# A change to a kernel

A Trainium2 kernel in raw Bass. Each change is traced through the code before it is run; then its result is given, and at the end why.

## The inputs

From the reference program:

~~~python
D_MODEL = 1024
BATCH = 1
SEQ = 4096
DEPTH = 1
D_MIX = D_MODEL
POOL_WIDTH = D_MIX // 2
RWKV_WIDTH = D_MIX - POOL_WIDTH
POOL_WINDOWS = (2, 4, 8, 16)
POOL_GROUPS = len(POOL_WINDOWS)
POOL_GROUP_DIM = POOL_WIDTH // POOL_GROUPS
RWKV_HEAD_DIM = 64
RWKV_HEADS = RWKV_WIDTH // RWKV_HEAD_DIM
DECAY_LORA = 64
ICLR_LORA = 64
GN_EPS = 64e-5
NORM_EPS = 1e-6
OFF_POOL_V = 0
OFF_POOL_G = OFF_POOL_V + POOL_WIDTH
OFF_R = OFF_POOL_G + POOL_WIDTH
OFF_K = OFF_R + RWKV_WIDTH
OFF_V = OFF_K + RWKV_WIDTH
OFF_WD = OFF_V + RWKV_WIDTH
OFF_AD = OFF_WD + DECAY_LORA
OFF_RG = OFF_AD + ICLR_LORA
D_IN_PROJ = OFF_RG + RWKV_WIDTH
SHIFT_COLS = OFF_RG - OFF_R
kernel_name = "hymba_pool_rwkv7_hybrid"
_drawn_inputs = setup_inputs
def setup_inputs(seed: int = 0) -> dict:
    key = jax.random.key(seed)
    ks = jax.random.split(key, 24)
    f = jnp.float32
    L = DEPTH
    nrm = lambda k, shp, sc: jax.random.normal(k, shp, f) * sc
    return {
        "x": jax.random.normal(ks[0], (BATCH, SEQ, D_MODEL), f),
        "c": jax.random.normal(ks[1], (BATCH, D_MODEL), f),
        "w_ada": nrm(ks[2], (L, D_MODEL, 3 * D_MODEL), D_MODEL ** -0.5),
        "b_ada": nrm(ks[3], (L, 3 * D_MODEL), 0.01),
        "norm_gain": 1.0 + nrm(ks[4], (L, D_MODEL), 0.05),
        "w_in": nrm(ks[5], (L, D_MODEL, D_IN_PROJ), D_MODEL ** -0.5),
        "pool_w": nrm(ks[6], (L, POOL_GROUPS, POOL_GROUP_DIM, POOL_GROUP_DIM), POOL_GROUP_DIM ** -0.5),
        "pool_scale": 1.0 + nrm(ks[7], (L, POOL_WIDTH), 0.1),
        "mu": jax.random.uniform(ks[8], (L, SHIFT_COLS), f),
        "w0": jax.random.uniform(ks[9], (L, RWKV_WIDTH), f, minval=-6.0, maxval=1.0),
        "w_lora_up": nrm(ks[10], (L, DECAY_LORA, RWKV_WIDTH), 0.1 * DECAY_LORA ** -0.5),
        "a0": nrm(ks[11], (L, RWKV_WIDTH), 0.1),
        "a_lora_up": nrm(ks[12], (L, ICLR_LORA, RWKV_WIDTH), 0.1 * ICLR_LORA ** -0.5),
        "k_k": 0.85 + nrm(ks[13], (L, RWKV_WIDTH), 0.05),
        "k_a": 1.0 + nrm(ks[14], (L, RWKV_WIDTH), 0.05),
        "r_k": nrm(ks[15], (L, RWKV_HEADS, RWKV_HEAD_DIM), 0.1),
        "lnx_w": 1.0 + nrm(ks[16], (L, RWKV_WIDTH), 0.05),
        "lnx_b": nrm(ks[17], (L, RWKV_WIDTH), 0.01),
        "w_out": nrm(ks[18], (L, D_MIX, D_MODEL), D_MIX ** -0.5),
        "final_gain": 1.0 + nrm(ks[19], (D_MODEL,), 0.05),
    }
def setup_inputs(seed=0):
    import zlib
    import numpy as np
    out = dict(_drawn_inputs(seed))
    spreads = {}
    factors = {'b_ada': 4.5, 'w_lora_up': 8.0, 'a0': 3.273, 'lnx_w': 3.616, 'lnx_b': 27.007}
    for name, (base, spread) in spreads.items():
        noise = np.random.default_rng([zlib.crc32(name.encode()), seed]).standard_normal(out[name].shape)
        drawn = base * np.exp(spread * noise) if base else spread * noise
        out[name] = __import__('jax').numpy.asarray(drawn.astype(out[name].dtype))
    for name, factor in factors.items():
        out[name] = (out[name] * factor).astype(out[name].dtype)
    return out
~~~

## The kernel

This version passes the check below. Parts that the changes do not touch are left out, as marked.

~~~python
from contextlib import ExitStack
import math
import concourse.bass as bass
from concourse import mybir
F32 = mybir.dt.float32
BF16 = mybir.dt.bfloat16
ALU = mybir.AluOpType
ACT = mybir.ActivationFunctionType
AX = mybir.AxisListType
P = 128
D = 1024
KT = D // P
SEQ = 4096
POOLW = 512
PT = POOLW // P
RW = 512
NP = RW // P
HD = 64
LORA = 64
WIN = (2, 4, 8, 16)
HALO = 15
# ... lines 22 to 24 left out
DECAY = math.exp(-0.5)
T1 = 512
N1 = SEQ // T1
J1 = T1 // P
TH = T1 // 2
KH = KT // 2
T2 = 128
N2 = SEQ // T2
C = 64
NC = T2 // C
MIX = 13
# ... lines 36 to 50 left out
    def __init__(self, sem, per, start=0):
        self.sem, self.per, self.start = sem, per, start
    def at(self, n, k):
        return n * self.per + (self.start + k)
class Steps:
    def __init__(self, eng, own):
        self.eng, self.own = eng, own
    def block(self, n):
        self.n, self.count = n, {}
    def __call__(self, ins, signal=None, hold=True):
        s = signal or self.own
        self.count[s] = self.count.get(s, 0) + 1
        ins.then_inc(s.sem, 1)
        if hold:
            self.eng.wait_ge(s.sem, s.at(self.n, self.count[s]))
    def wait(self, signal, k, back=0):
        self.eng.wait_ge(signal.sem, signal.at(self.n, k - back * signal.per))
# ... lines 68 to 71 left out
def rows_of(view, n):
    if isinstance(n, int):
        return view[n]
    part = view[bass.ds(n, 1)]
    return part.rearrange("a p d -> (a p) d") if len(part.shape) == 3 else part.rearrange("a p j d -> (a p) j d")
def let_through(eng, gate):
    eng.sem_inc(gate, 1)
def loop(eng, start, end, step=1):
    return eng.bass.Fori(start, end, step, engines=bass.OrderedEngineSet([eng.engine]), hint_back_edge=True)
def wide(v):
    return v.unsqueeze(2).broadcast_to([P, NP, T2])
def chunks(t):
    return t.rearrange("p a (c t) -> p a c t", t=C)
def half(e):
    return slice(HD * e, HD * e + HD)
def build(nc, A, out):
    h1 = nc.dram_tensor("h1_dram", (SEQ, D), F32, kind="Internal").ap()
    xt = nc.dram_tensor("xt_dram", (N2, P, KT, T2), F32, kind="Internal").ap()
    ctx = ExitStack()
    with ctx:
        def sb(name, shape, dt=F32, stack=ctx):
            return stack.enter_context(nc.sbuf_tensor(name, shape, dt))
        def sem(name, stack=ctx):
            return stack.enter_context(nc.semaphore(name))
        banks = [ctx.enter_context(nc.psum_tensor(f"banks{b}", [P, n, 512], F32)) for b, n in ((0, 2), (2, 2), (4, 1), (5, 2), (7, 1))]
        bank = [t[:, i] for t, n in zip(banks, (2, 2, 1, 2, 1)) for i in range(n)]
# ... lines 98 to 110 left out
        ones = sb("ones", [P, HD])
# ... lines 112 to 119 left out
        omu = sb("omu", [P, MIX])
        negv = sb("negv", [P, 2, NP])
        oka = sb("oka", [P, NP])
        eps = sb("eps", [P, 3])
# ... lines 124 to 130 stand in the diff
        def w2_tile(k, t):
            group, q = w2_group(t)
            return group[:, k, q * P:(q + 1) * P]
        w2_in = [sem(f"w2_in{t0}") for t0, _, _ in W2]
# ... lines 135 to 139 left out
        mm_ps1, sum_ready1, diff_ready1, h_ready1, yc_ready1 = (Signal(sem(n), k) for n, k in (
# ... lines 141 to 143 left out
        def first_pass():
# ... lines 145 to 147 left out
            raw_u_in = [sem(f"raw_u_in{k}", st) for k in range(0, KT, 2)]
# ... lines 149 to 162 left out
            part = [fgain[:, i * TH:(i + 1) * TH] for i in range(3)]
            inv_cnt = rows[:, 0:PT * 16].rearrange("p (g t) -> p g t", g=PT)
            stat = rows[:, PT * 16:PT * 16 + 3 * J1].rearrange("p (a j) -> p a j", a=3)
            xT = sb("xT", [P, KT, T1], stack=tiles)
# ... lines 167 to 182 left out
            xT_ps = Signal(sem("xT_ps", st), KT)
            xT_ready = Signal(sem("xT_ready", st), KT)
# ... lines 185 to 339 left out
                def project(n, first=False, late=None):
                    for g in range(PT):
                        project_pair(n, g, first, late)
# ... lines 343 to 618 left out
            def vector(dve, meanwhile):
# ... lines 620 to 664 left out
                link(nc.vector.tensor_scalar(omu[:, :], v("mu", 0, MIX), -1.0, 1.0, ALU.mult, ALU.add))
                link(nc.vector.tensor_scalar(negv[:, 0, :], v("w0", 0, NP), -1.0, None, ALU.mult))
                link(nc.vector.tensor_scalar(negv[:, 1, :], v("a0", 0, NP), -1.0, None, ALU.mult))
                link(nc.vector.tensor_scalar(oka[:, :], v("k_a", 0, NP), -1.0, 1.0, ALU.mult, ALU.add))
# ... lines 669 to 715 left out
                def differences(n, g, first=False):
# ... lines 717 to 728 left out
                    nc.vector.scalar_tensor_tensor(out=gc[:, g, lo:], in0=w[:, HALO + lo:], scalar=1.0 / WIN[g], in1=u[:, g, HALO + lo:],
                                                   op0=ALU.mult, op1=ALU.subtract).then_inc(diff_ready.sem, 1)
                def mixed(n, first=False):
# ... lines 732 to 734 left out
                    if not first:
                        s.wait(out_ps, 2 * J1, back=1)
                    for b in range(2):
                        of = slice(2 * b, 2 * b + 2)
                        nc.vector.tensor_tensor(yc[:, of, :], gc[:, of, :], gate[:, of, :], ALU.mult).then_inc(yc_ready.sem, 1)
                def residual(n, i):
# ... lines 741 to 746 left out
                    nc.vector.tensor_tensor(xr[:, j, o], bank[BANK_OUT[h]][:, :], xr[:, j, o], ALU.add).then_inc(h_ready.sem, 1)
# ... lines 748 to 808 left out
        def second_pass():
            st = ctx
            def new(name, shape, dt=F32):
                return sb(name, shape, dt, stack=st)
# ... lines 813 to 832 stand in the diff
            LA = [new(f"LA{e}", [P, NP, NC, 2, C]) for e in range(2)]
            SV = [new(f"SV{e}", [P, NP, HD]) for e in range(2)]
            AI = new("AI", [P, 2, NC, 2, 2, HD])
            WL = new("WL", [P, 2, NC, 2, HD])
            bonus = [new("bonus0", [P, NP, T2])]
# ... lines 838 to 843 left out
            LX = new("LX", [P, 2, NC, 2, 2, HD])
# ... lines 845 to 850 left out
            xT_loaded = [sem(f"xT_loaded{j}", st) for j in range(2)]
            h_loaded, stored = sem("h_loaded", st), sem("stored", st)
            wo2_ready, zero_ready, zero_link, set_link = (
                sem("wo2_ready", st), sem("zero_ready", st), sem("zero_link", st), sem("set_link", st))
# ... lines 855 to 858 left out
            pool_own = signal("pool2_own", NC)
            act_own = signal("act2_own", 1)
# ... lines 861 to 871 stand in the diff
            lora_ps = signal("lora_ps", 2)
            e_ready = signal("e_ready", 2 * NP)
            clamp_ready = signal("clamp_ready", 2)
# ... lines 875 to 882 stand in the diff
            rn_ready = signal("rn_ready", 1)
            rk_ready = signal("rk_ready", 1)
            bonus_ps = signal("bonus_ps", 1)
            lhs_ready = signal("lhs_ready", 1)
# ... lines 887 to 896 left out
            bk_ready = signal("bk_ready", 1)
# ... lines 898 to 926 left out
            out_ready = signal("out_ready", 1)
# ... lines 928 to 936 stand in the diff
            def each_block(eng, run):
# ... lines 938 to 944 left out
            def sync(sp):
                def load_xT(n, par, first=False):
# ... lines 947 to 953 stand in the diff
                    sp.dma_start(rows_of(out_t, n), hr[:, :]).then_inc(stored, 16)
                    sp.wait_ge(stored, n * 16 + 16)
                def run(n, first, ahead, par):
# ... lines 957 to 961 left out
                    sp.dma_start(hr[:, :], rows_of(h1_t, n)).then_inc(h_loaded, 16)
# ... lines 963 to 970 left out
            def tensor(pe):
                s = Steps(pe, None)
                nx = Steps(pe, None)
                pv = Steps(pe, None)
                def by_halves(o, lhsT, rhs, start=True, stop=True):
# ... lines 976 to 1006 stand in the diff
                                last.then_inc(lora_ps.sem, 1)
                def key_norm():
                    nx.wait(kk2_ready, 1)
                    by_halves(bank[4], head_sum, rn[:, :, :].rearrange(flat)).then_inc(norm_ps.sem, 1)
                def bonus_sum():
                    s.wait(rk_ready, 1)
                    s.wait(mix_ready, 4)
# ... lines 1014 to 1016 left out
                def variance():
                    pv.wait(ysq_ready, 1)
                    by_halves(bank[6], head_mean, rs[:, :, :].rearrange(flat)).then_inc(var_ps.sem, 1)
# ... lines 1020 to 1025 left out
                def inverses(fill, other, first):
# ... lines 1027 to 1043 left out
                    if first:
                        pe.wait_ge(zero_ready, 2)
# ... lines 1046 to 1076 left out
                def state_and_output(j, first=False):
# ... lines 1078 to 1091 left out
                    for p in range(NP):
                        for e in range(2):
                            o = bank[6][half(e), p * HD:(p + 1) * HD]
# ... lines 1095 to 1101 stand in the diff
                    if first:
                        pe.wait_ge(wo2_ready, 1)
                    else:
                        variance()
                    bonus_sum()
                    if first:
                        pe.wait_ge(h_ready1.sem, h_ready1.at(N1 - 1, 2 * J1))
                    else:
                        pv.wait(sum_ready, 1)
                    let_through(pe, pe_gate)
# ... lines 1112 to 1118 stand in the diff
                    s.wait(bk_ready, 1)
                    s.wait(rg_ready, 1)
                    if not first:
                        pv.wait(rs_ready, 1)
                    let_through(pe, pe_gate)
                    for j in range(NC):
                        for p in range(NP):
                            for e in range(2):
                                o = j * 256 + p * HD
                                last = nc.tensor.transpose(bank[(6, 0)[e]][:, o:o + HD], BK[half(e), p, j].rearrange(flat),
                                                           ident[half(e), half(e)])
                    last.then_inc(bt_ps.sem, 1)
                    s.wait(lhs_ready, 1)
                    for j in range(NC):
                        if j:
                            s.wait(v_ready, NC)
                        for p in range(NP):
                            for e in range(2):
                                last = nc.tensor.matmul(bank[((2, 3), (4, 7))[j][e]][:, p * P:(p + 1) * P], BK[half(e), p, j].rearrange(flat),
# ... lines 1138 to 1144 stand in the diff
                    nx.block(n + 1)
# ... lines 1146 to 1160 stand in the diff
                    fill(2, halves=True)
                    if ahead:
                        key_norm()
                    from_state(1)
                    fill(1, halves=True)
# ... lines 1166 to 1193 stand in the diff
                    out_half(1)
                return prologue, blocks
            def scalar(act):
                s = Steps(act, act_own)
# ... lines 1198 to 1217 stand in the diff
                        hd(nc.scalar.activation(sig[:, i, p], bank[2 + i][:, p * P:(p + 1) * P], ACT.Exp, scale=-1.0,
                                                bias=negv[:, i, p:p + 1]), e_ready, hold=False)
# ... lines 1220 to 1223 left out
                def key_square():
                    hd.wait(kk_ready, 1)
                    hd(nc.scalar.activation(rn[:, :, :], kk[:, :, :], ACT.Square), kk2_ready, hold=False)
                def key_scale():
                    hd.wait(norm_ps, 1)
                    hd(nc.scalar.activation(rn[:, :, :].rearrange(flat), bank[4][:, :], ACT.Ln, bias=eps[:, 1:2]))
                    hd(nc.scalar.activation(rn[:, :, :], rn[:, :, :], ACT.Exp, scale=-0.5), rn_ready)
# ... lines 1231 to 1239 stand in the diff
                    pv(nc.scalar.activation(rs[:, :, :], rs[:, :, :], ACT.Exp, scale=-0.5), rs_ready)
# ... lines 1241 to 1247 left out
                def take_step(i):
                    for a in range(2):
                        if i < LV:
                            s.wait(wt_ready, piece(i + 1, a))
                            to, of = LX[:, a].rearrange("p j q x t -> p j (q x t)"), step_banks[a][:, :, 0:256]
                        elif i < STEPS - 1:
                            s.wait(w_ready, piece(i + 1, a))
                            to, of = (x[:, :, :, 1] for x in (LX[:, a], step_banks[a][:, :, :].rearrange("p j (q x t) -> p j q x t", q=4, x=2)))
                            of = of[:, :, 0:2]
                        else:
                            s.wait(step_ps, piece(i, a))
                            to, of = LX[:, a, :, :, 0], step_banks[a][:, :, 0:P].rearrange("p j (q t) -> p j q t", q=2)
# ... lines 1260 to 1272 left out
                def run(n, first, ahead, par):
# ... lines 1274 to 1279 left out
                    for j in range(NC):
                        s(nc.scalar.activation(Vt[:, j].rearrange(flat), bank[(5, 7)[j]][:, 0:256], ACT.Copy), v_ready, hold=bool(j))
                    for b in range(2):
# ... lines 1283 to 1303 stand in the diff
                    s(nc.scalar.activation(rgate[:, :, :], rgate[:, :, :], ACT.Exp, scale=-1.0), gsig_ready)
                    take_step(4)
                    take_step(5)
# ... lines 1307 to 1313 stand in the diff
                    if ahead:
# ... lines 1315 to 1324 left out
                        key_scale()
# ... lines 1326 to 1344 stand in the diff
                sigmoid(0)
# ... lines 1346 to 1352 left out
            def gpsimd(pool):
# ... lines 1354 to 1356 left out
                def copy(to, of, one):
                    return nc.gpsimd.tensor_tensor(to, of, one, ALU.mult)
                def ones_of(part):
                    return ones[part, :].unsqueeze(1).broadcast_to([HD, NP, HD])
                def head(n):
                    hd.block(n)
                    hd.wait(k2_ready, 1)
                    hd.wait(exps_ready, 1)
                    for e in range(2):
                        h = half(e)
                        hd(nc.gpsimd.tensor_tensor(BK[h, :, :, 1 - e], chunks(k2[h]), chunks(egi[h]), ALU.mult),
                           kt_ready if e else head_pool)
# ... lines 1369 to 1376 stand in the diff
                    for j in range(NC):
# ... lines 1378 to 1390 left out
                pool.wait_ge(diff_ready1.sem, diff_ready1.at(N1 - 1, PT))
                pool.wait_ge(mm_ps1.sem, mm_ps1.at(N1 - 1, 7 * PT))
                pool.wait_ge(xT_stored, 16 * J1 * N1)
                pool.wait_ge(yc_ready1.sem, yc_ready1.at(N1 - 1, 2))
                for t in [*LA, *SV]:
# ... lines 1396 to 1402 stand in the diff
                for to in (AI[:, :, :, :, 1, :].rearrange("p a j q t -> p (a j) q t"), WL[:, :, :, :, :].rearrange("p a j q t -> p (a j) q t")):
                    k += 1
                    one = [P, 2 * NC, 2, HD]
                    copy(to, ident64[:, :].unsqueeze(1).unsqueeze(1).broadcast_to(one), ones[:, :].unsqueeze(1).unsqueeze(1).broadcast_to(one))\
                        .then_inc(zero_link, 1)
                    pool.wait_ge(zero_link, k)
                pool.sem_inc(zero_ready, 1)
                each_block(pool, run)
            def vector(dve):
                s = Steps(dve, dve_own)
                hd = Steps(dve, head_dve)
# ... lines 1414 to 1429 stand in the diff
                    hd.wait(eth_ready, 1)
# ... lines 1431 to 1438 stand in the diff
                def decay_sum():
# ... lines 1440 to 1463 stand in the diff
                        pv(nc.vector.scalar_tensor_tensor(out=Y[:, p], in0=Y[:, p], scalar=v("lnx_w", p), in1=rs[:, p],
                                                          op0=ALU.mult, op1=ALU.mult), hold=(p == NP - 1))
# ... lines 1466 to 1487 left out
                def state_sum(j):
                    s.wait(s_ps, j + 1)
                    for e in range(2):
                        h = half(e)
                        s(nc.vector.tensor_tensor(stmp[h], per_head(bank[7][h, 0:256]), SV[e][h], ALU.add),
                          sum_ready if e and j else None, hold=bool(e) or j > 0)
# ... lines 1494 to 1509 left out
                def turn(a):
                    s(nc.vector.transpose(W[:, a].rearrange("p j q t -> p (j q t)"), WT[:, a].rearrange("p j q t -> p (j q t)")),
                      w_ready, hold=False)
# ... lines 1513 to 1524 left out
                def run(n, first, ahead, par):
                    s.block(n)
                    hd.block(n + 1)
                    if not first:
                        pv.block(n - 1)
                        pv.wait(y_ps, NC)
# ... lines 1531 to 1549 stand in the diff
                            s.wait(gram_ps, 2 * j + e + 1)
# ... lines 1551 to 1553 left out
                        for e in range(2):
                            h = half(e)
                            s(nc.vector.tensor_tensor(AI[h, :, j, :, 0], SM[j][e][h, :, 0].rearrange("q (a p) t -> q a p t", a=2),
                                                      ident64[h, :].unsqueeze(1).unsqueeze(1).broadcast_to([HD, 2, 2, HD]), ALU.add),
                              hold=bool(e and j))
# ... lines 1559 to 1563 left out
                    factor(0)
# ... lines 1565 to 1571 stand in the diff
                    factor(2)
                    s.wait(erg_ready, 1)
                    s(nc.vector.tensor_scalar(rgate[:, :, :], rgate[:, :, :], LN_MAX, None, ALU.min), gclamp_ready)
                    factor(3)
# ... lines 1576 to 1582 stand in the diff
                    s.wait(gsig_ready, 1)
                    s(nc.vector.tensor_tensor(rgate[:, :, :], rgate[:, :, :], rg[:, :, :], ALU.mult), rgate_ready)
                    take_r(0)
# ... lines 1586 to 1593 stand in the diff
                        clamp(1)
                    s.wait(y_ps, 1)
                    new_state(0, s, s_ready)
                    if ahead:
# ... lines 1598 to 1609 stand in the diff
                between = []
# ... lines 1611 to 1633 stand in the diff
                    first_residual(N1 - 1, 3)
# ... lines 1635 to 1650 left out
        first, second = first_pass(), second_pass()
        with nc.Block() as block:
            @block.sync
            def _(sp):
# ... lines 1655 to 1658 left out
            def _(pe):
                prologue, blocks = second[1](pe)
# ... lines 1661 to 1663 left out
            def _(act):
# ... lines 1665 to 1692 left out
~~~

## The check

Each version is built for the chip and then run in the instruction-level simulator with its race detector on. The run must end, and the outputs must be finite and agree with the reference within bounds. A version can fail by a data race, a semaphore race, a deadlock, NaN or inf, wrong values, a read of memory that it has not written, or a refusal by the build. The simulator fills memory that was never written with NaN and refuses most reads of bytes that still belong to an earlier tile.

## Change 1, to the kernel above

~~~diff
--- before.py
+++ after.py
@@ -124,7 +124,7 @@
         def v(name, t=0, n=1):
             return vec[:, ROWS[name][0] + t:ROWS[name][0] + t + n]
         junk = sb("junk", [P, D], BF16)
-        W2 = ((0, 4, 0), (4, 4, 4096), (8, 4, 8192), (13, 4, 12288), (12, 1, 16384))
+        W2 = ((8, 4, 0), (4, 4, 4096), (0, 4, 8192), (13, 4, 12288), (12, 1, 16384))
         def w2_group(t):
             t0, n, at = next(g for g in W2 if g[0] <= t < g[0] + g[1])
             return wts[:, at:at + KT * n * P].rearrange("p (k c) -> p k c", k=KT), t - t0
@@ -813,20 +813,20 @@
             def signal(name, per, start=0):
                 return Signal(sem(name, st), per, start)
             hr = gate_row
-            xT = [new(f"xT2{j}", [P, KT, T2]) for j in range(2)]
-            mix = new("mix", [P, MIX, T2])
-            prev = new("prev", [P, MIX, 1 + T2])
+            xT = new("xT2", [P, KT, 2, T2])
+            mix = new("mix", [P, MIX, 2, T2])
+            prev = new("prev", [P, 2, 2, 2, 1 + T2])
+            carry = new("carry", [P, MIX])
             rg = new("rg", [P, NP, T2])
             th = new("th", [P, T2])
             sig = new("sig", [P, 2, NP, T2])
             G = new("G", [P, NP, T2])
-            egx = new("egx", [P, NP, T2])
+            decay = new("decay", [P, NP, NC, 1 + C])
             egi = new("egi", [P, NP, T2])
             kk = new("kk", [P, NP, T2])
             rn = new("rn", [P, NP, T2])
-            t2 = new("t2", [P, NP, T2])
             k2 = new("k2", [P, NP, T2])
-            rk = new("rk", [P, NP, T2])
+            rk = sig[:, 0]
             BK = new("BK", [P, NP, NC, 2, C])
             dend = new("dend", [P, NP, NC])
             hstat = new("hstat", [P, 3])
@@ -861,11 +861,12 @@
             act_half = signal("act_half", NC)
             tail_act = signal("tail_act", 1)
             tail_dve = signal("tail_dve", 2 * NP + 1)
-            group_ps = signal("group_ps", 5)
+            group_ps = signal("group_ps", 5, 4)
             rg_ready = signal("rg_ready", 1)
-            mix_in = signal("mix_in", MIX)
-            mix_ready = signal("mix_ready", 4)
-            carry_ready = signal("carry_ready", 1)
+            mix_in = signal("mix_in", 4, 4)
+            mix_ready = signal("mix_ready", 4, 4)
+            taken = signal("taken", 4, 4)
+            carried = signal("carried", 4, 4)
             eth_ready = signal("eth_ready", 1)
             k2_ready = signal("k2_ready", 1)
             th_ready = signal("th_ready", 1)
@@ -875,8 +876,7 @@
             ln_own = signal("ln_own", 2)
             sig_ready = signal("sig_ready", 2)
             G_ready = signal("G_ready", 1)
-            gprev_ready = signal("gprev_ready", 1)
-            exps_ready = signal("exps_ready", 3)
+            exps_ready = signal("exps_ready", 2)
             kk_ready = signal("kk_ready", 1)
             kk2_ready = signal("kk2_ready", 1)
             norm_ps = signal("norm_ps", 1)
@@ -928,9 +928,14 @@
             QUARTERS = ((0, 0), (1, 1), (0, 1), (1, 0))
             def piece(i, a):
                 return 2 * i + a + 1
-            GROUPS = [(12, 1, 0), (0, 4, 1), (4, 4, 0), (8, 4, 1), (13, 4, 0)]
-            MIXED = [1, 5, 9, 13]
-            SLOTS = [(gr, q, k) for gr, (_, n, _) in enumerate(GROUPS) for q in range(n) for k in (0, KT // 2)]
+            GROUPS = ([(0, 2, 0), (2, 2, 1), (10, 1, 0), (11, 1, 1), (13, 4, 0)],
+                      [(12, 1, 0), (4, 2, 1), (6, 2, 0), (8, 2, 1), (13, 4, 0)])
+            GATE = 4
+            SLOTS = [[(gr, q, k) for gr, (_, w, _) in enumerate(g) for q in range(w) for k in range(0, KT, KT // 2 if gr == GATE else KT // 4)]
+                     for g in GROUPS]
+            def both(b, q, seg=None):
+                t = bank[b][:, q * 2 * T2:(q + 1) * 2 * T2].rearrange("p (s t) -> p s t", s=2)
+                return t if seg is None else t[:, seg]
             h1_t = h1.rearrange("(m p) d -> m p d", p=P)
             out_t = out[0].rearrange("(m p) d -> m p d", p=P)
             flat = "p a b -> p (a b)"
@@ -947,7 +952,7 @@
                     if not first:
                         sp.wait_ge(group_ps.sem, group_ps.at(n - 2, 5))
                         let_through(sp, sp_gate)
-                    sp.dma_start(xT[par][:, :, :], rows_of(xt, n)).then_inc(xT_loaded[par], 16)
+                    sp.dma_start(xT[:, :, par, :], rows_of(xt, n)).then_inc(xT_loaded[par], 16)
                 def store(n):
                     sp.wait_ge(out_ready.sem, out_ready.at(n, 1))
                     let_through(sp, sp_gate)
@@ -976,31 +981,51 @@
                     for c in range(2):
                         last = nc.tensor.matmul(o[half(c)], lhsT[:, half(c)], rhs, start=start, stop=stop)
                     return last
-                def project(m, n, par, prologue=False, halves=False):
-                    gr, q, k0 = SLOTS[m]
-                    t0, w, b = GROUPS[gr]
+                def project(m, n, par, prologue=False, halves=False, seg=None):
+                    gr, q, k0 = SLOTS[par][m]
+                    t0, w, b = GROUPS[par][gr]
                     if q == 0 and k0 == 0:
                         if gr == 0:
-                            pe.wait_ge(xT_loaded[par], (n - par) * 8 + 16)
-                            if not prologue:
+                            if prologue:
+                                for j in range(2 if seg is None else 1):
+                                    pe.wait_ge(xT_loaded[j], 16)
+                                if seg is None:
+                                    nx.wait(mix_ready, 3, back=1)
+                            else:
+                                pe.wait_ge(xT_loaded[par], (n - par) * 8 + 16)
+                                if seg is None:
+                                    pe.wait_ge(xT_loaded[1 - par], (n + 1 - (1 - par)) * 8 + 16)
                                 s.wait(bt_ready, 2)
                         elif gr > 1:
                             nx.wait(mix_ready, gr - 1)
-                        elif not prologue:
+                        elif prologue:
+                            if seg is None:
+                                nx.wait(mix_ready, 4, back=1)
+                        else:
                             s.wait(prep_ready, 1)
                         if prologue:
-                            pe.wait_ge(w2_in[[g[0] for g in W2].index(t0)], 32 if t0 == 12 else 16)
-                    for k in range(k0, k0 + KT // 2):
-                        last = (by_halves if halves else nc.tensor.matmul)(
-                            bank[b][:, q * P:(q + 1) * P], w2_tile(k, t0 + q), xT[par][:, k, :],
-                            start=(k == 0), stop=(k == KT - 1))
-                    if q == w - 1 and k0:
+                            pe.wait_ge(*w2_landed(t0))
+                    one = nc.tensor.matmul if not halves else by_halves
+                    for k in range(k0, k0 + (KT // 2 if gr == GATE else KT // 4)):
+                        if gr == GATE:
+                            to, x = bank[b][:, q * P:(q + 1) * P], xT[:, k, par]
+                        elif seg is None:
+                            to, x = bank[b][:, q * 2 * T2:(q + 1) * 2 * T2], xT[:, k].rearrange("p s t -> p (s t)")
+                        else:
+                            to, x = both(b, q, seg), xT[:, k, seg]
+                        last = one(to, w2_tile(k, t0 + q), x, start=(k == 0), stop=(k == KT - 1))
+                    if q == w - 1 and last_slot(par, m):
                         last.then_inc(group_ps.sem, 1)
-                def low_rank():
-                    nx.wait(mix_ready, 1)
+                def last_slot(par, m):
+                    return m + 1 == len(SLOTS[par]) or SLOTS[par][m + 1][0] != SLOTS[par][m][0]
+                def w2_landed(t):
+                    i = next(i for i, g in enumerate(W2) if g[0] <= t < g[0] + g[1])
+                    return w2_in[i], 32 if W2[i][0] == 12 else 16
+                def low_rank(pb):
+                    nx.wait(mix_ready, 1, back=1 - pb)
                     nx.wait(th_ready, 1)
                     for p in range(NP):
-                        for i, (part, rhs) in enumerate(((slice(0, LORA), th[0:LORA, :]), (slice(LORA, P), mix[LORA:P, 12, :]))):
+                        for i, (part, rhs) in enumerate(((slice(0, LORA), th[0:LORA, :]), (slice(LORA, P), mix[LORA:P, 12, pb]))):
                             last = nc.tensor.matmul(bank[2 + i][:, p * P:(p + 1) * P], up[part, p * P:(p + 1) * P], rhs,
                                                     start=True, stop=True)
                             if p == NP - 1:
@@ -1095,7 +1120,7 @@
                             nc.tensor.matmul(o, UV[j][e][:, p], SM[j][e][:, p, 1], start=True, stop=False)
                             last = nc.tensor.matmul(o, SV[e][:, p], LA[e][:, p, j, 1], start=False, stop=True)
                     last.then_inc(y_ps.sem, 1)
-                def front(n, first=False):
+                def front(n, first=False, par=0):
                     s.block(n)
                     if not first:
                         pv.block(n - 1)
@@ -1112,7 +1137,7 @@
                     for p in range(NP):
                         for r, c in QUARTERS:
                             j = int(r == c)
-                            last = nc.tensor.matmul(bank[(5, 7)[j]][half(c), p * HD:(p + 1) * HD], mix[half(r), 8 + p, j * C:(j + 1) * C],
+                            last = nc.tensor.matmul(bank[(5, 7)[j]][half(c), p * HD:(p + 1) * HD], mix[half(r), 8 + p, par, j * C:(j + 1) * C],
                                                     center[half(r), half(r)], start=True, stop=True)
                     last.then_inc(vt_ps.sem, 1)
                     s.wait(kt_ready, 1)
@@ -1138,7 +1163,7 @@
                                                         LA[e][half(e), p, j].rearrange(flat), start=True, stop=True)
                                 if p == NP - 1:
                                     last.then_inc(gram_ps.sem, 1)
-                def back(n, first=False, ahead=True, par=0):
+                def back(n, first=False, ahead=2, par=0):
                     s.block(n)
                     if not first:
                         pv.block(n - 1)
@@ -1146,15 +1171,15 @@
                     m = [0]
                     def fill(k=1, halves=False):
                         for _ in range(k):
-                            if ahead and m[0] < len(SLOTS):
-                                project(m[0], n + 1, 1 - par, halves=halves)
+                            if ahead and m[0] < len(SLOTS[1 - par]):
+                                project(m[0], n + 1, 1 - par, halves=halves, seg=1 if ahead == 1 else None)
                                 m[0] += 1
                     fill(6)
                     s.wait(bt_ready, 2)
                     inverses(fill, (lambda h: None) if first else out_half, first)
                     from_state(0, first)
                     if ahead:
-                        low_rank()
+                        low_rank(1 - par)
                     solve(0)
                     fill(2, halves=True)
                     state_and_output(0, first)
@@ -1166,28 +1191,32 @@
                     solve(1)
                     fill(2, halves=True)
                     state_and_output(1)
-                    fill(len(SLOTS), halves=True)
+                    fill(len(SLOTS[1 - par]), halves=True)
                 def prologue():
+                    nx.block(-1)
+                    pe.wait_ge(sum_ready1.sem, sum_ready1.at(N1 - 1, 7 * PT))
+                    for m in range(len(SLOTS[1])):
+                        if SLOTS[1][m][0] != GATE:
+                            project(m, -1, 1, prologue=True, seg=0)
                     nx.block(0)
-                    pe.wait_ge(sum_ready1.sem, sum_ready1.at(N1 - 1, 7 * PT))
-                    for m in range(len(SLOTS)):
+                    for m in range(len(SLOTS[0])):
                         project(m, 0, 0, prologue=True)
-                    low_rank()
+                    low_rank(0)
                     key_norm()
                 def blocks():
                     front(0, True)
                     back(0, True)
-                    front(1)
+                    front(1, par=1)
                     back(1, par=1)
                     front(2)
                     for n in range(2, N2 - 3, 2):
                         back(n)
-                        front(n + 1)
+                        front(n + 1, par=1)
                         back(n + 1, par=1)
                         front(n + 2)
-                    back(N2 - 2)
-                    front(N2 - 1)
-                    back(N2 - 1, ahead=False, par=1)
+                    back(N2 - 2, ahead=1)
+                    front(N2 - 1, par=1)
+                    back(N2 - 1, ahead=0, par=1)
                     pv.block(N2 - 1)
                     variance()
                     out_half(0)
@@ -1198,20 +1227,37 @@
                 hd = Steps(act, head_act)
                 nx = Steps(act, None)
                 pv = Steps(act, tail_act)
-                def take_group(n, gr):
+                def take_group(n, par, gr, seg=None):
                     nx.block(n)
-                    t0, w, b = GROUPS[gr]
-                    nx.wait(group_ps, gr + 1)
-                    if gr == 4:
+                    t0, w, b = GROUPS[par][gr]
+                    if isinstance(n, int) and n < 0:
+                        act.wait_ge(group_ps.sem, gr + 1)
+                    else:
+                        nx.wait(group_ps, gr + 1)
+                    if gr == GATE:
                         nx(nc.scalar.activation(rg[:, :, :].rearrange(flat), bank[b][:, :], ACT.Copy), rg_ready, hold=False)
                         return
+                    before, col = prev[:, b], carry[:, t0:t0 + w]
+                    f = par if seg is None else seg
+                    nx.count[taken] = nx.count[carried] = nx.count[mix_in] = gr
+                    if not (isinstance(n, int) and n < 1):
+                        nx.wait(carried, gr + 1, back=2)
+                    else:
+                        act.wait_ge(zero_ready, 1)
+                    nc.scalar.activation(before[:, 0:w, f, 0:1], col.unsqueeze(2), ACT.Copy)
                     for q in range(w):
-                        src = bank[b][:, q * P:(q + 1) * P]
-                        t = t0 + q
-                        nx(nc.scalar.activation(prev[:, t, 1:], src, ACT.Copy, scale=v("mu", t)), mix_in, hold=False)
-                def exp_tanh():
-                    hd.wait(mix_ready, 1)
-                    hd(nc.scalar.activation(th[0:LORA, :], mix[0:LORA, 12, :], ACT.Exp, scale=-2.0), eth_ready)
+                        to, of = (before[:, q, :, 1:], both(b, q)) if seg is None else (before[:, q, seg, 1:], both(b, q, seg))
+                        ins = nc.scalar.activation(to, of, ACT.Copy, scale=v("mu", t0 + q))
+                    nx(ins, taken)
+                    if seg is None:
+                        nx(nc.scalar.activation(before[:, 0:w, 1 - f, 0:1], before[:, 0:w, f, T2:T2 + 1], ACT.Copy), mix_in, hold=False)
+                        f = 1 - f
+                    else:
+                        act.sem_inc(mix_in.sem, 1)
+                    nx(nc.scalar.activation(col.unsqueeze(2), before[:, 0:w, f, T2:T2 + 1], ACT.Copy), carried, hold=False)
+                def exp_tanh(pb):
+                    hd.wait(mix_ready, 1, back=1 - pb)
+                    hd(nc.scalar.activation(th[0:LORA, :], mix[0:LORA, 12, pb], ACT.Exp, scale=-2.0), eth_ready)
                 def exp_low_rank(i):
                     hd.wait(lora_ps, i + 1)
                     for p in range(NP):
@@ -1231,9 +1277,7 @@
                 def decays():
                     hd.wait(G_ready, 1)
                     hd(nc.scalar.activation(egi[:, :, :], G[:, :, :], ACT.Exp, scale=DECAY), exps_ready)
-                    hd.wait(gprev_ready, 1)
-                    hd(nc.scalar.activation(sig[:, 0], G[:, :, :], ACT.Exp, scale=-DECAY), exps_ready)
-                    hd(nc.scalar.activation(egx[:, :, :], egx[:, :, :], ACT.Exp, scale=-DECAY), exps_ready)
+                    hd(nc.scalar.activation(decay[:, :, :, 1:], chunks(G), ACT.Exp, scale=-DECAY), exps_ready)
                 def group_scale():
                     pv.wait(var_ps, 1)
                     pv(nc.scalar.activation(rs[:, :, :].rearrange(flat), bank[6][:, :], ACT.Ln, bias=eps[:, 2:3]))
@@ -1283,21 +1327,21 @@
                         s.wait(bt_ps, 1)
                         s(nc.scalar.activation(BT[b][:, :, :, :].rearrange("p j a b -> p (j a b)"), bank[(6, 0)[b]][:, :], ACT.Copy), bt_ready)
                     if ahead:
-                        s.wait(carry_ready, 1)
-                        take_group(n + 1, 0)
+                        seg = 1 if ahead == 1 else None
+                        take_group(n + 1, 1 - par, 0, seg)
                     if first:
                         act.wait_ge(h_stored, 16 * J1 * N1)
                     take_step(0)
                     second_values(UV[1])
                     if ahead:
-                        exp_tanh()
+                        exp_tanh(1 - par)
                     take_step(1)
                     if not first:
                         pv.wait(y2_ready, 1)
                     s(nc.scalar.activation(rgate[:, :, :], rg[:, :, :], ACT.Exp, scale=-1.0), erg_ready)
                     take_step(2)
                     if ahead:
-                        take_group(n + 1, 1)
+                        take_group(n + 1, 1 - par, 1, seg)
                     take_step(3)
                     s.wait(gclamp_ready, 1)
                     s(nc.scalar.activation(rgate[:, :, :], rgate[:, :, :], ACT.Ln, bias=1.0), gln_own)
@@ -1307,7 +1351,7 @@
                     if not first:
                         residual_norm(n - 1)
                     if ahead:
-                        take_group(n + 1, 2)
+                        take_group(n + 1, 1 - par, 2, seg)
                     if ahead:
                         exp_low_rank(0)
                     take_u(0)
@@ -1326,19 +1370,21 @@
                     take_u(1)
                     if ahead:
                         decays()
-                        take_group(n + 1, 3)
+                        take_group(n + 1, 1 - par, 3, seg)
                     take_y(1)
                     s(nc.scalar.activation(rs[:, :, :], Y[:, :, :], ACT.Square), ysq_ready)
                     if ahead:
                         s.wait(rgate_ready, 1)
-                        take_group(n + 1, 4)
+                        take_group(n + 1, 1 - par, GATE)
                         hd.end("act head")
                     s.end("act")
                 hd.block(0)
-                take_group(0, 0)
-                exp_tanh()
-                for gr in range(1, 5):
-                    take_group(0, gr)
+                take_group(-1, 1, 0, 0)
+                exp_tanh(0)
+                for gr in range(1, GATE):
+                    take_group(-1, 1, gr, 0)
+                for gr in range(GATE + 1):
+                    take_group(0, 0, gr)
                 exp_low_rank(0)
                 exp_low_rank(1)
                 key_square()
@@ -1369,8 +1415,6 @@
                     hd.end("pool head")
                 def run(n, first, ahead, par):
                     s.block(n)
-                    s.wait(mix_ready, 4)
-                    s(copy(prev[:, :, 0:1], prev[:, :, T2:T2 + 1], ones[:, 0:MIX].unsqueeze(2)), carry_ready)
                     if not first:
                         pv.block(n - 1)
                         pv.wait(y2_ready, 1)
@@ -1396,7 +1440,10 @@
                     k += 1
                     nc.gpsimd.memset(t[:], 0.0).then_inc(zero_link, 1)
                     pool.wait_ge(zero_link, k)
-                nc.gpsimd.memset(prev[:, :, 0:1], 0.0).then_inc(zero_ready, 1)
+                nc.gpsimd.memset(decay[:, :, :, 0:1], 1.0).then_inc(zero_link, 1)
+                k += 1
+                pool.wait_ge(zero_link, k)
+                nc.gpsimd.memset(carry[:, :], 0.0).then_inc(zero_ready, 1)
                 pool.wait_ge(zero_ready, 1)
                 head(0)
                 pool.wait_ge(h_ready1.sem, h_ready1.at(N1 - 1, 2 * J1))
@@ -1414,16 +1461,16 @@
                 nx = Steps(dve, None)
                 pv = Steps(dve, tail_dve)
                 fn = Steps(dve, None)
-                def shift(n, i):
+                def shift(n, par, i, seg=None):
                     nx.block(n)
-                    t0, w, _ = GROUPS[i]
+                    t0, w, b = GROUPS[par][i]
                     nx.count[mix_ready] = i
-                    nx.wait(mix_in, MIXED[i])
-                    b = GROUPS[i][2]
+                    nx.wait(mix_in, i + 1)
                     for q in range(w):
                         t = t0 + q
-                        ins = nc.vector.scalar_tensor_tensor(out=mix[:, t], in0=bank[b][:, q * P:(q + 1) * P], scalar=omu[:, t:t + 1],
-                                                             in1=prev[:, t, 0:T2], op0=ALU.mult, op1=ALU.add)
+                        of = slice(0, 2) if seg is None else seg
+                        ins = nc.vector.scalar_tensor_tensor(out=mix[:, t, of], in0=both(b, q)[:, of], scalar=omu[:, t:t + 1],
+                                                             in1=prev[:, b, q, of, 0:T2], op0=ALU.mult, op1=ALU.add)
                         if q == w - 1:
                             nx(ins, mix_ready)
                 def tanh():
@@ -1431,8 +1478,8 @@
                     hd(nc.vector.tensor_scalar_add(th[0:LORA, :], th[0:LORA, :], 1.0))
                     hd(nc.vector.reciprocal(th[0:LORA, :], th[0:LORA, :]))
                     hd(nc.vector.tensor_scalar(th[0:LORA, :], th[0:LORA, :], 2.0, -1.0, ALU.mult, ALU.add), th_ready)
-                def key():
-                    hd(nc.vector.tensor_tensor(kk[:, :, :], mix[:, 4:8, :], wide(v("k_k", 0, NP)), ALU.mult), kk_ready)
+                def key(pb):
+                    hd(nc.vector.tensor_tensor(kk[:, :, :], mix[:, 4:8, pb], wide(v("k_k", 0, NP)), ALU.mult), kk_ready)
                 def clamp(i):
                     hd.wait(e_ready, NP * (i + 1))
                     hd(nc.vector.tensor_scalar(sig[:, i], sig[:, i], LN_MAX, None, ALU.min), clamp_ready)
@@ -1440,24 +1487,22 @@
                     hd.wait(sig_ready, 1)
                     hd(nc.vector.tensor_tensor_scan(G[:, :, :].rearrange(flat), restart[:, :], sig[:, 0].rearrange(flat), 0.0,
                                                     ALU.mult, ALU.add), G_ready)
-                def decay_ahead():
-                    hd(nc.vector.tensor_tensor(egx[:, :, :], G[:, :, :], sig[:, 0], ALU.subtract), gprev_ready, hold=False)
-                def new_key():
+                def new_key(pb):
                     hd.wait(sig_ready, 2)
                     for p in range(NP):
-                        hd(nc.vector.tensor_scalar(t2[:, p], sig[:, 1, p], v("k_a", p), oka[:, p:p + 1], ALU.mult, ALU.add), hold=(p == NP - 1))
-                    hd(nc.vector.tensor_tensor(k2[:, :, :], mix[:, 4:8, :], t2[:, :, :], ALU.mult), k2_ready)
-                    hd(nc.vector.tensor_tensor(rk[:, :, :], mix[:, 0:4, :], k2[:, :, :], ALU.mult), rk_ready)
+                        hd(nc.vector.tensor_scalar(k2[:, p], sig[:, 1, p], v("k_a", p), oka[:, p:p + 1], ALU.mult, ALU.add), hold=(p == NP - 1))
+                    hd(nc.vector.tensor_tensor(k2[:, :, :], mix[:, 4:8, pb], k2[:, :, :], ALU.mult), k2_ready)
+                    hd(nc.vector.tensor_tensor(rk, mix[:, 0:4, pb], k2[:, :, :], ALU.mult), rk_ready)
                 def taken_key():
                     hd.wait(rn_ready, 1)
                     hd(nc.vector.tensor_tensor(kk[:, :, :], kk[:, :, :], rn[:, :, :], ALU.mult))
-                    hd(nc.vector.scalar_tensor_tensor(out=t2[:, :, :], in0=kk[:, :, :], scalar=-1.0, in1=sig[:, 1],
+                    hd(nc.vector.scalar_tensor_tensor(out=rn[:, :, :], in0=kk[:, :, :], scalar=-1.0, in1=sig[:, 1],
                                                       op0=ALU.mult, op1=ALU.mult))
                 def decayed_key():
                     hd.wait(exps_ready, 1)
                     for e in range(2):
                         h = half(e)
-                        hd(nc.vector.tensor_tensor(BK[h, :, :, e], chunks(t2[h]), chunks(egi[h]), ALU.mult), bk_ready if e else None, hold=False)
+                        hd(nc.vector.tensor_tensor(BK[h, :, :, e], chunks(rn[h]), chunks(egi[h]), ALU.mult), bk_ready if e else None, hold=False)
                 def group_scale(par):
                     pv.wait(rs_ready, 1)
                     for p in range(NP):
@@ -1531,19 +1576,18 @@
                     s.wait(exps_ready, 2)
                     for e in range(2):
                         h = half(e)
-                        s(nc.vector.tensor_tensor(LA[e][h, :, :, 1], chunks(mix[h, 0:4]), chunks(sig[h, 0]), ALU.mult), hold=False)
+                        s(nc.vector.tensor_tensor(LA[e][h, :, :, 1], chunks(mix[h, 0:4, par]), decay[h, :, :, 1:], ALU.mult), hold=False)
                     if first:
                         between[0]()
-                    s.wait(exps_ready, 3)
                     for e in range(2):
                         h = half(e)
-                        s(nc.vector.tensor_tensor(LA[e][h, :, :, 0], chunks(kk[h]), chunks(egx[h]), ALU.mult), lhs_ready if e else None,
+                        s(nc.vector.tensor_tensor(LA[e][h, :, :, 0], chunks(kk[h]), decay[h, :, :, 0:C], ALU.mult), lhs_ready if e else None,
                           hold=False)
                     if not first:
                         new_state(NC - 1, pv, carried_ready)
-                    s(nc.vector.tensor_copy(dend[:, :, :].unsqueeze(3), chunks(sig[:, 0])[:, :, :, C - 1:C]), hold=False)
+                    s(nc.vector.tensor_copy(dend[:, :, :].unsqueeze(3), decay[:, :, :, C:C + 1]), hold=False)
                     s.wait(bonus_ps, 1)
-                    s(nc.vector.tensor_tensor(bonus[par][:, :, :].rearrange(flat), bank[1][:, :], mix[:, 8:12, :].rearrange(flat), ALU.mult),
+                    s(nc.vector.tensor_tensor(bonus[par][:, :, :], bank[1].rearrange("p (a b) -> p a b", b=T2), mix[:, 8:12, par], ALU.mult),
                       prep_ready)
                     for j in range(NC):
                         for e in range(2):
@@ -1565,7 +1609,7 @@
                     if not first:
                         group_gate()
                     if ahead:
-                        shift(n + 1, 0)
+                        shift(n + 1, 1 - par, 0, 1 if ahead == 1 else None)
                     factor(1)
                     if ahead:
                         tanh()
@@ -1576,7 +1620,7 @@
                     if not first:
                         residual(n - 1, 0)
                     if ahead:
-                        shift(n + 1, 1)
+                        shift(n + 1, 1 - par, 1, 1 if ahead == 1 else None)
                     last_factor()
                     if not first:
                         residual(n - 1, 1)
@@ -1586,8 +1630,8 @@
                     if not first:
                         final_norm(n - 1)
                     if ahead:
-                        shift(n + 1, 2)
-                        key()
+                        shift(n + 1, 1 - par, 2, 1 if ahead == 1 else None)
+                        key(1 - par)
                         clamp(0)
                     state_sum(0)
                     if ahead:
@@ -1598,12 +1642,11 @@
                         decay_sum()
                     take_r(1)
                     if ahead:
-                        decay_ahead()
-                        new_key()
+                        new_key(1 - par)
                     state_sum(1)
                     if ahead:
                         taken_key()
-                        shift(n + 1, 3)
+                        shift(n + 1, 1 - par, 3, 1 if ahead == 1 else None)
                         decayed_key()
                         hd.end("dve head")
                     s.end("dve")
@@ -1611,23 +1654,24 @@
                 def prologue(first_residual):
                     hd.block(0)
                     dve.wait_ge(zero_ready, 1)
-                    shift(0, 0)
+                    shift(-1, 1, 0, 0)
                     tanh()
-                    shift(0, 1)
+                    shift(-1, 1, 1, 0)
                     dve.wait_ge(w2_in[4], 32)
                     for t in range(NP):
                         nc.vector.tensor_tensor(wo2[:, t, :], wo2[:, t, :], gate_row[:, :], ALU.mult).then_inc(set_link, 1)
                     dve.wait_ge(set_link, NP)
                     dve.sem_inc(wo2_ready, 1)
-                    shift(0, 2)
-                    key()
-                    shift(0, 3)
+                    shift(-1, 1, 2, 0)
+                    key(0)
+                    shift(-1, 1, 3, 0)
+                    for i in range(GATE):
+                        shift(0, 0, i)
                     clamp(0)
                     clamp(1)
                     decay_sum()
-                    decay_ahead()
                     first_residual(N1 - 1, 0)
-                    new_key()
+                    new_key(0)
                     first_residual(N1 - 1, 1)
                     taken_key()
                     first_residual(N1 - 1, 2)
~~~

### Trace

1. Hunks in order.
- W2: column groups 8 and 0 swap list places and `wts` offsets.
- Buffers: one `xT` with a segment axis; `mix` gains two segments; `prev` becomes [2 slots, 2 tiles, 2 segments, 129]; new `carry`, `decay`; `egx`, `t2` and the `rk` buffer go; `rk = sig[:, 0]`.
- Signals: `group_ps`, `mix_in`, `mix_ready` get start 4; `taken`, `carried` are new; `exps_ready` becomes 2; `carry_ready`, `gprev_ready` go.
- `GROUPS`, `SLOTS` depend on parity; `both` is a 256-column view.
- xT load destination; `project`, `low_rank`, `front`, `back`, prologue on PE.
- ACT `take_group`, `exp_tanh`, `decays`. Pool: carry copy removed, two memsets added. DVE: `shift`, key operations, LA, dend, bonus.

2. Space per partition. `mix` grows 6656 bytes, `prev` goes from 6708 to 4128, `carry` adds 52, `decay` is 2080 against 2048, and `t2` and `rk` release 4096. Net is +64 bytes. Buffers between `prev` and `BK` move by up to about 6.7 KB; which first-pass tiles lay there is not printed.

3. Signal arithmetic. `at(n,k)=n*per+start+k`. For block -1, `mix_in`, `mix_ready`, `taken`, `carried` give k, so four groups leave 4 and `at(0,1)=5`. `group_ps` has per 5, start 4: block -1 skips GATE and posts 4; `at(0,1)=5`. `at(-1,1)` would be 0, but ACT uses `act.wait_ge(group_ps.sem, gr + 1)` there. Counts agree.

4. Coverage. An even block computes tiles 0..3, 10, 11 for n and n+1; an odd one 12 and 4..9 for n and n+1. Block -1 with seg=0 supplies 12 and 4..9 of block 0. Block 31 (N2-1) runs seg=1, its r and tiles 10, 11 having come with block 30. Every tile of every block is written once.

5. Does the token shift continue across pairs? `before[..., f, 0:1]` takes `carry`, the other segment takes column T2 of the first, and `carry` takes the last column of the second. Block 1 waits `carried` at 1*4+4+gr+1-8 = gr+1, the post of block -1; block 2 waits 5+gr, that of block 0. Same group tables two blocks apart. Blocks -1 and 0 wait `zero_ready`, posted by the memset of `carry`. For seg=0 the carry is column T2 of segment 0, the predecessor of block 1. Correct.

6. Can `prev` be overwritten while DVE reads it? Group 2 shares slot 0 with group 0; ACT waits `group_ps` of group 2, and PE began that group after `nx.wait(mix_ready, gr - 1)` = shift 0 done. Group 0 of the next block follows PE's `s.wait(mix_ready, 4)` in `bonus_sum`. In the prologue `back=1` gives 3 and 4 for groups 0 and 1. The carry copy has `hold=False`, but another group's held `taken` stands before its slot is reused, and ScalarE is FIFO.

7. Bank conflicts. ACT holds on `taken` before `mix_in`, so DVE reads the bank after ACT is done. With seg set, `act.sem_inc(mix_in.sem, 1)` is a sequencer increment, which the Trainium skill's PSUM page says is no completion signal for engine work; here the held wait on `taken` precedes it, which closes the concern. PE rewrites the bank after `mix_ready`.

8. PE shapes. 2 tiles of 256 fp32 columns fill one bank; the widest moving operand is 256. Tiles in a bank accumulate one after another, so the clear by `start=(k == 0)` hits no open group, as the PSUM rules in the Trainium skill require. `last_slot` posts once per group. `w2_landed` finds t0=10 in group 8 and returns 32 for t0=12.

9. `mix` reuse. Odd block m writes segment 0 for m+1 during run(m-1). Segment 0 of block m-1: keys were used in its head by DVE; tile 12 by `low_rank`, whose result DVE already consumed; values by PE matmuls against `center` before group m's matmuls, and by DVE's bonus product before DVE's shifts for block m. r of an odd block is overwritten in the following block's shift 0, after LA and `rk` on DVE. Closed. `low_rank(pb)` with pb=0 waits the previous block's group 0, the writer of tile 12.

10. `decay`. Column 0 is 1.0 by memset, waited through `zero_link` (k increments before each wait); columns 1: hold exp(-DECAY·G). Exclusive decay is that array shifted by one within a chunk, equal to exp of G minus sig if `restart` is per chunk, as its former use at `C - 1` indicates. `dend` at index C matches. ACT overwrites after `G_ready`, which DVE posts after its LA and dend reads.

11. `rk` over `sig[:, 0]`: `decay_sum` holds on `G_ready` before `new_key` writes it, and `decays` no longer touches sig. PE's `bonus_sum` precedes the next `lora_ps`, for which ACT waits. `k2` in place has held steps; old `k2` readers in Pool precede `gram_ps`. `rn` takes t2's role: the kk product is held first, and the next `key_square` follows `kk_ready`, later in DVE order. Pool's and DVE's `exps_ready` 1 remains egi, and 2 is decay.

12. Own-signal counts: removed operations used named signals; `new_key`, `taken_key`, LA and dend keep their unnamed steps. The printed counts stay equal to the constants.

13. xT loads. `(n - par) * 8 + 16` and the partner's form give whole multiples per buffer; block 30 waits 256 for xT 31, the sixteenth odd load. Reuse waits `group_ps.at(n - 2, 5)`, after the last pair reading it. Now block n+1 needs xT n+2 during back(n). The place of the load in `run` on SP is left out; ahead of the store it would be early enough.

14. `ahead == 1` must be true only at block 30. PE passes 2, 1, 0 itself. What `each_block` gives the others is left out; True would equal 1, while an integer count would fit. Not decided on the page.

15. Fill pacing. Group ends are 8, 16, 20, 24, 32 slots for parity 0 and 4, 12, 20, 28, 36 for parity 1, against 2, 10, 18, 26, 34. ACT blocks at group 0 before `take_step(0)` and at group 1 before `take_step(3)`. PE must have issued 8 and 16 slots by then; `fill(6)` gives 6, and the rest come inside `inverses`, left out. A cycle is possible there but no printed line forms one. GATE closes with the final `fill`.

16. Prologue order. ACT and DVE take -1 groups 0..3, then 0 groups 0..3, as PE does; `tanh` follows `exp_tanh`, which needs `mix_ready` 1 only; `low_rank(0)` comes after all groups. No cycle.

17. Weighing. No certain fault is met. The riskiest new access is `prev`/`carry` reuse across pairs, closed by `nx.wait(carried, gr + 1, back=2)` and the held `taken`. The leftover risk is a deadlock through pacing, load order or the `ahead` value in unprinted lines. The forecast is a pass.

Verdict before the run: it passes the check (chance of passing: 66 in 100).

### Result

The version passed the check. It also gave the right result on a Trainium2 chip.

## Why change 1 passed

A near version deadlocked:

~~~text
DeadlockException: Deadlock detected!
simulate(): machine quiescent with 9 timeline(s) still parked — deadlock:
  Core 0: DVE waits for ACT, ACT waits for DVE.
  The program has branches, so an instruction said to be still to come may never run.
  Core 0: DVE is stuck at I-18872 (TensorScalarPtr, kernel.py:1476): eth_ready (Sem195) is 0 and must be >= 1. ACT I-16565 (Activation, kernel.py:1258) would add 1, but ACT is stuck at it; 5 more instructions would add to it.
[cut]
~~~

From that version to this one:

~~~diff
--- before.py
+++ after.py
@@ -862,5 +862,5 @@
             tail_act = signal("tail_act", 1)
             tail_dve = signal("tail_dve", 2 * NP + 1)
-            group_ps = signal("group_ps", 5, 5)
+            group_ps = signal("group_ps", 5, 4)
             rg_ready = signal("rg_ready", 1)
             mix_in = signal("mix_in", 4, 4)
@@ -1023,5 +1023,5 @@
                     return w2_in[i], 32 if W2[i][0] == 12 else 16
                 def low_rank(pb):
-                    nx.wait(mix_ready, 1)
+                    nx.wait(mix_ready, 1, back=1 - pb)
                     nx.wait(th_ready, 1)
                     for p in range(NP):
@@ -1199,5 +1199,4 @@
                         if SLOTS[1][m][0] != GATE:
                             project(m, -1, 1, prologue=True, seg=0)
-                    pe.sem_inc(group_ps.sem, 1)
                     nx.block(0)
                     for m in range(len(SLOTS[0])):
@@ -1232,5 +1231,8 @@
                     nx.block(n)
                     t0, w, b = GROUPS[par][gr]
-                    nx.wait(group_ps, gr + 1)
+                    if isinstance(n, int) and n < 0:
+                        act.wait_ge(group_ps.sem, gr + 1)
+                    else:
+                        nx.wait(group_ps, gr + 1)
                     if gr == GATE:
                         nx(nc.scalar.activation(rg[:, :, :].rearrange(flat), bank[b][:, :], ACT.Copy), rg_ready, hold=False)
@@ -1255,5 +1257,5 @@
                     nx(nc.scalar.activation(col.unsqueeze(2), before[:, 0:w, f, T2:T2 + 1], ACT.Copy), carried, hold=False)
                 def exp_tanh(pb):
-                    hd.wait(mix_ready, 1)
+                    hd.wait(mix_ready, 1, back=1 - pb)
                     hd(nc.scalar.activation(th[0:LORA, :], mix[0:LORA, 12, pb], ACT.Exp, scale=-2.0), eth_ready)
                 def exp_low_rank(i):
~~~

The easiest place to break was the start-up of the pairing. Tile 12 now stands only in the odd table, `(12, 1, 0)`, so block 0's low-rank input comes from block -1's group 0. ACT's prologue runs `take_group(-1, 1, 0, 0)`, then `exp_tanh(0)`; the waits of `exp_tanh` count under `hd.block(0)`, while `take_group` sets its own `nx.block(-1)`.

`mix_ready` has per 4 and start 4. With `back=1 - pb` and pb = 0, the wait is 0·4+4+1-4 = 1, which DVE's `shift(-1, 1, 0, 0)` posts before `tanh()`. For pb = 1 the wait falls on the block's own group 0, which is tile 12.

The near version had `hd.wait(mix_ready, 1)`, which is 5. The fifth post is that of `shift(0, 0, 0)`, which DVE issues only after `tanh()`, and `tanh()` waits for `eth_ready`. The message shows this ring: DVE at I-18872 needs `eth_ready` at 1, and ACT's I-16565, which would add it, is stuck. The printed part of the message does not name the semaphore ACT awaits, but by the hunk header `@@ -1255,5 +1257,5 @@` line 1258 of the near version is the `th` activation that directly follows `hd.wait(mix_ready, 1)`. The deciding rule comes from the code: a wait must not need a post that its own engine's partner issues only after that wait passes.

The chip gave the right result for this version; the near version on a chip is not run.

The trace in hindsight. The forecast was right. Step 16 decided it: "which needs `mix_ready` 1 only" is correct, but it gives no arithmetic and does not quote `back=1 - pb`; step 17 then ranks `prev`/`carry` reuse as riskiest.

Step 2, "move by up to about 6.7 KB": in declaration order the buffers between `prev` and `BK` move by at most 6656-2580+52+32 = 4160 bytes; only `prev` itself moves by 6656. Step 9, "overwritten in the following block's shift 0": shift 0 writes r tiles 0 and 1; shift 1 writes 2 and 3.

Steps 13, 14 and 15 rested on left-out lines (load place, `ahead` values, `inverses`); the run shows no deadlock from them. Step 12's constants are also only partly printed.

To carry over. When a change moves a tile's production to the previous block's group, recompute every wait on that signal for the first block, and check that the engine expected to post the value is not itself waiting behind the waiter.
